# A change to a kernel

A Trainium2 kernel in Tile. Each change is traced through the code before it is run; then its result is given, and at the end why.

## The reference

~~~python
import jax, jax.numpy as jnp
from jax import lax
import numpy as np
D_MODEL = 1024
BATCH = 1
SEQ = 512
DEPTH = 1
DEC_BATCH = 1
DEC_SEQ = 64
PAST_LEN = 512
CHUNK = 64
D_A = D_MODEL
D_B = D_MODEL
CONV_A_WIDTH = 3
CONV_B_WIDTH = 31
D_FF = 2816
D_IN = 3 * D_A + 2 * D_B + 2 * D_MODEL
EPS = 1e-6
kernel_name = "hybrid_streaming_conv_encoder_step"
def rms_norm(x, g):
    xf = x.astype(jnp.float32)
    y = xf * lax.rsqrt(jnp.mean(xf * xf, axis=-1, keepdims=True) + EPS)
    return (y * g.astype(jnp.float32)).astype(x.dtype)
def layer_norm(x, g, b):
    xf = x.astype(jnp.float32)
    mu = jnp.mean(xf, axis=-1, keepdims=True)
    var = jnp.mean(jnp.square(xf - mu), axis=-1, keepdims=True)
    y = (xf - mu) * lax.rsqrt(var + EPS)
    return (y * g.astype(jnp.float32) + b.astype(jnp.float32)).astype(x.dtype)
def swiglu_ffn(x, w_gate_up, w_down):
    gate, up = jnp.split(x @ w_gate_up, 2, axis=-1)
    return (jax.nn.silu(gate) * up) @ w_down
def causal_depthwise_conv(x, hist, w):
    width = w.shape[0]
    xp = jnp.concatenate([hist.astype(x.dtype), x], axis=1)
    y = lax.conv_general_dilated(
        xp, w[:, None, :].astype(x.dtype), window_strides=(1,), padding="VALID",
        dimension_numbers=("NWC", "WIO", "NWC"), feature_group_count=x.shape[-1])
    new_hist = xp[:, xp.shape[1] - (width - 1):]
    return y, new_hist
def encoder_layer(x, hist_a, hist_b, ffn1_norm, ffn1_w_gate_up, ffn1_w_down, mix_norm, w_in,
                  conv_a_w, conv_b_w, conv_b_bias, conv_b_ln_g, conv_b_ln_b,
                  w_a_out, w_b_out, w_out, ffn2_norm, ffn2_w_gate_up, ffn2_w_down):
    x = x + 0.5 * swiglu_ffn(rms_norm(x, ffn1_norm), ffn1_w_gate_up, ffn1_w_down)
    h = rms_norm(x, mix_norm)
    p = h @ w_in
    cuts = [D_A, 2 * D_A, 3 * D_A, 3 * D_A + 2 * D_B, 3 * D_A + 2 * D_B + D_MODEL]
    a_b, a_c, a_v, b_u, gate_a, gate_b = jnp.split(p, cuts, axis=-1)
    a_conv, new_a = causal_depthwise_conv(a_c * a_v, hist_a, conv_a_w)
    y_a = (a_b * a_conv) @ w_a_out
    glu = b_u[..., :D_B] * jax.nn.sigmoid(b_u[..., D_B:])
    b_conv, new_b = causal_depthwise_conv(glu, hist_b, conv_b_w)
    b_act = jax.nn.silu(layer_norm(b_conv + conv_b_bias, conv_b_ln_g, conv_b_ln_b))
    y_b = b_act @ w_b_out
    merged = jax.nn.sigmoid(gate_a) * y_a + jax.nn.sigmoid(gate_b) * y_b
    x = x + merged @ w_out
    x = x + 0.5 * swiglu_ffn(rms_norm(x, ffn2_norm), ffn2_w_gate_up, ffn2_w_down)
    return x, new_a, new_b
def setup_inputs(seed: int = 0) -> dict:
    key = jax.random.key(seed)
    k = jax.random.split(key, 24)
    f32 = jnp.float32
    def nrm(kk, shape, scale):
        return jax.random.normal(kk, shape, f32) * scale
    def gain(kk, shape):
        return 1.0 + 0.02 * jax.random.normal(kk, shape, f32)
    L = DEPTH
    return {
        "x_prompt": nrm(k[0], (BATCH, SEQ, D_MODEL), 1.0),
        "x_sample": nrm(k[1], (DEC_BATCH, DEC_SEQ, D_MODEL), 1.0),
        "cache_conv_a": nrm(k[2], (L, DEC_BATCH, CONV_A_WIDTH - 1, D_A), 1.0),
        "cache_conv_b": nrm(k[3], (L, DEC_BATCH, CONV_B_WIDTH - 1, D_B), 1.0),
        "ffn1_norm": gain(k[4], (L, D_MODEL)),
        "ffn1_w_gate_up": nrm(k[5], (L, D_MODEL, 2 * D_FF), D_MODEL ** -0.5),
        "ffn1_w_down": nrm(k[6], (L, D_FF, D_MODEL), D_FF ** -0.5),
        "mix_norm": gain(k[7], (L, D_MODEL)),
        "w_in": nrm(k[8], (L, D_MODEL, D_IN), D_MODEL ** -0.5),
        "conv_a_w": nrm(k[9], (L, CONV_A_WIDTH, D_A), CONV_A_WIDTH ** -0.5),
        "conv_b_w": nrm(k[10], (L, CONV_B_WIDTH, D_B), CONV_B_WIDTH ** -0.5),
        "conv_b_bias": nrm(k[11], (L, D_B), 0.02),
        "conv_b_ln_g": gain(k[12], (L, D_B)),
        "conv_b_ln_b": nrm(k[13], (L, D_B), 0.02),
        "w_a_out": nrm(k[14], (L, D_A, D_MODEL), D_A ** -0.5),
        "w_b_out": nrm(k[15], (L, D_B, D_MODEL), D_B ** -0.5),
        "w_out": nrm(k[16], (L, D_MODEL, D_MODEL), D_MODEL ** -0.5),
        "ffn2_norm": gain(k[17], (L, D_MODEL)),
        "ffn2_w_gate_up": nrm(k[18], (L, D_MODEL, 2 * D_FF), D_MODEL ** -0.5),
        "ffn2_w_down": nrm(k[19], (L, D_FF, D_MODEL), D_FF ** -0.5),
        "final_norm": gain(k[20], (D_MODEL,)),
    }
def reference(x_prompt, x_sample, cache_conv_a, cache_conv_b, ffn1_norm, ffn1_w_gate_up,
              ffn1_w_down, mix_norm, w_in, conv_a_w, conv_b_w, conv_b_bias, conv_b_ln_g,
              conv_b_ln_b, w_a_out, w_b_out, w_out, ffn2_norm, ffn2_w_gate_up, ffn2_w_down,
              final_norm):
    xp, xs = x_prompt, x_sample
    pa, pb, sa, sb = [], [], [], []
    for l in range(DEPTH):
        w = (ffn1_norm[l], ffn1_w_gate_up[l], ffn1_w_down[l], mix_norm[l], w_in[l],
             conv_a_w[l], conv_b_w[l], conv_b_bias[l], conv_b_ln_g[l], conv_b_ln_b[l],
             w_a_out[l], w_b_out[l], w_out[l], ffn2_norm[l], ffn2_w_gate_up[l], ffn2_w_down[l])
        zero_a = jnp.zeros((xp.shape[0], CONV_A_WIDTH - 1, D_A), xp.dtype)
        zero_b = jnp.zeros((xp.shape[0], CONV_B_WIDTH - 1, D_B), xp.dtype)
        xp, hpa, hpb = encoder_layer(xp, zero_a, zero_b, *w)
        xs, hsa, hsb = encoder_layer(xs, cache_conv_a[l], cache_conv_b[l], *w)
        pa.append(hpa); pb.append(hpb); sa.append(hsa); sb.append(hsb)
    y_prompt = rms_norm(xp, final_norm)
    y_sample = rms_norm(xs, final_norm)
    new_conv_a_prompt = jnp.stack(pa, axis=0)
    new_conv_b_prompt = jnp.stack(pb, axis=0)
    new_conv_a_sample = jnp.stack(sa, axis=0)
    new_conv_b_sample = jnp.stack(sb, axis=0)
    return (y_prompt, y_sample, new_conv_a_prompt, new_conv_b_prompt, new_conv_a_sample, new_conv_b_sample)
_drawn_inputs = setup_inputs
def setup_inputs(seed=0):
    import zlib
    import numpy as np
    out = dict(_drawn_inputs(seed))
    spreads = {}
    factors = {'ffn1_norm': 4.79,
     'conv_b_bias': 5.01,
     'conv_b_ln_g': 46.387,
     'conv_b_ln_b': 45.075,
     'ffn2_norm': 8.0,
     'final_norm': 8.704,
     'cache_conv_a': 5.662}
    for name, (base, spread) in spreads.items():
        noise = np.random.default_rng([zlib.crc32(name.encode()), seed]).standard_normal(out[name].shape)
        drawn = base * np.exp(spread * noise) if base else spread * noise
        out[name] = __import__('jax').numpy.asarray(drawn.astype(out[name].dtype))
    for name, factor in factors.items():
        out[name] = (out[name] * factor).astype(out[name].dtype)
    return out
~~~

## The kernel

This version passes the check below.

~~~python
from contextlib import ExitStack, contextmanager
import concourse.bass as bass
import concourse.tile as tile
from concourse import mybir
from concourse._compat import with_exitstack
F32 = mybir.dt.float32
F32R = mybir.dt.float32r
I32 = mybir.dt.int32
AF = mybir.ActivationFunctionType
ALU = mybir.AluOpType
P = 128
D = 1024
KT = D // P
DFF = 2816
FT = DFF // P
SEQ = 512
DSEQ = 64
T = SEQ + DSEQ
H = T // 2
EPS = 1e-6
WA, WB = 3, 31
HA, HB = WA - 1, WB - 1
LA = HA + SEQ + HA + DSEQ
LB = HB + SEQ + HB + DSEQ
R_N1, R_NM, R_N2, R_NF = 0, 1, 2, 3
R_CA = 4
R_CB = R_CA + WA
R_BIAS = R_CB + WB
R_LG, R_LB = R_BIAS + 1, R_BIAS + 2
R_HA = R_LB + 1
R_HB = R_HA + HA
NPAR = R_HB + HB
NHIST = 2 * HB + 2 * HA
GROUPS = (range(0, FT // 2), range(FT // 2, FT))
LATE = range(5, KT)
FIRST_KS = (1, 3, 4)
FIRST_AT = (1, 3)
WARM = 10
@with_exitstack
def tile_encoder_step(
    ctx: ExitStack,
    tc: tile.TileContext,
    x, params, ffn1_gu, ffn1_dn, w_in, w_a_out, w_b_out, w_out, ffn2_gu, ffn2_dn,
    y, hist,
):
    nc = tc.nc
    cpool = ctx.enter_context(tc.tile_pool(name="cpool", bufs=1))
    wraw = ctx.enter_context(tc.tile_pool(name="wraw", bufs=3))
    wsp = ctx.enter_context(tc.tile_pool(name="wsp", bufs=3))
    act = ctx.enter_context(tc.tile_pool(name="act", bufs=42))
    conv = ctx.enter_context(tc.tile_pool(name="conv", bufs=KT))
    tmp = ctx.enter_context(tc.tile_pool(name="tmp", bufs=4))
    rpool = ctx.enter_context(tc.tile_pool(name="rpool", bufs=1))
    mmps = ctx.enter_context(tc.tile_pool(name="mmps", bufs=3, space=bass.MemoryType.PSUM))
    auxps = ctx.enter_context(tc.tile_pool(name="auxps", bufs=2, space=bass.MemoryType.PSUM))
    uid = [0]
    def nm(s):
        uid[0] += 1
        return f"{s}_{uid[0]}"
    def atile(dt=F32, n=T):
        return act.tile([P, LB], dt, tag="act", name=nm("act"))[:, :n]
    def ctile():
        return conv.tile([P, T], F32, tag="c", name=nm("c"))
    def ttile():
        return tmp.tile([P, T], F32, tag="tmp", name=nm("tmp"))
    def psum2():
        return mmps.tile([P, 2, 512], F32, tag="mm", name=nm("mm"))
    def halves(ap):
        return ap.rearrange("p (s n) -> p s n", s=2)
    def half(ap, s):
        return ap[:, s * H : (s + 1) * H]
    @contextmanager
    def background():
        at = tc.cur_priority
        tc.cur_priority = at + 1_000_000
        yield
        tc.cur_priority = at
    ones = cpool.tile([P, P], F32, tag="ones", name="ones")
    nc.gpsimd.memset(ones, 1.0)
    ones_r = cpool.tile([P, P], F32R, tag="ones_r", name="ones_r")
    eps = cpool.tile([P, 1], F32, tag="eps", name="eps")
    nc.gpsimd.memset(eps, EPS)
    prm_src = params.rearrange("p (r j) -> p r j", j=KT)
    gains = cpool.tile([P, R_CA, KT], F32, tag="gains", name="gains")
    nc.scalar.dma_start(gains, prm_src[:, :R_CA, :])
    prm = cpool.tile([P, NPAR - R_CA, KT], F32, tag="prm", name="prm")
    hst = cpool.tile([P, KT, NHIST], F32, tag="hst", name="hst")
    X = [cpool.tile([P, T], F32, tag=f"x{j}", name=f"x{j}") for j in range(KT)]
    def table(func):
        t = cpool.tile([P, 1], F32, tag="table", name=nm("table"))
        nc.scalar.activation(t, eps, func)
    table(AF.Silu)
    nc.scalar.copy(ones_r, ones)
    warm = auxps.tile([P, 512], F32, tag="aux", name="warm")
    for _ in range(WARM):
        nc.tensor.matmul(warm[:, :P], ones, ones, start=True, stop=True)
    def par(j, r, n=1):
        return gains[:, r : r + n, j] if r < R_CA else prm[:, r - R_CA : r - R_CA + n, j]
    class Stream:
        def __init__(self, ahead):
            self.src, self.ready, self.ahead, self.done = [], {}, ahead, 0
        def add(self, w, row0, k, col0, eng="dve", kept=False):
            ap = w[0, row0 : row0 + k * P, col0 : col0 + P].rearrange("(k p) n -> p k n", p=P)
            self.src.append((ap, k, eng, kept))
            return len(self.src) - 1
        def prep(self):
            n = self.done
            self.done += 1
            ap, k, eng, kept = self.src[n]
            raw = wraw.tile([P, KT, P], F32, tag="raw", name=nm("raw"))[:, :k, :]
            nc.sync.dma_start(raw, ap)
            if kept:
                hi, lo = (atile(F32R, k * P).rearrange("p (k n) -> p k n", n=P) for _ in range(2))
            else:
                hi, lo = (
                    wsp.tile([P, KT, P], F32R, tag=t, name=nm(t))[:, :k, :] for t in ("whi", "wlo")
                )
            nc.scalar.copy(hi, raw)
            e = nc.gpsimd if eng == "pool" else nc.vector
            e.tensor_tensor(lo, raw, hi.bitcast(F32), op=ALU.subtract)
            self.ready[n] = (hi, lo)
        def get(self, n):
            while self.done < min(len(self.src), n + 1 + self.ahead):
                self.prep()
            return self.ready.pop(n)
    ws = Stream(2)
    plan = {}
    def plan_tile(name, w, row0, ks, col0, **how):
        plan[name] = []
        for k in ks:
            plan[name].append(ws.add(w, row0, k, col0, **how))
            row0 += k * P
    FIRST = [("f1", "g", 0), ("f1", "u", 0), ("f1", "g", 1)]
    def gu_col(part, i):
        return i * P + (DFF if part == "u" else 0)
    def plan_ffn(f, gu, dn):
        for g, grp in enumerate(GROUPS):
            for i in grp:
                for part in "gu":
                    if (f, part, i) not in plan:
                        plan_tile((f, part, i), gu, 0, (KT,), gu_col(part, i))
            for j in range(KT):
                kept = f == "f2" and g == 1 and j in LATE
                plan_tile(
                    (f, "d", g, j), dn, grp[0] * P, (4, 4, 3) if kept else (6, 5), j * P, kept=kept
                )
    for name in FIRST:
        plan[name] = []
    row = 0
    for k in FIRST_KS:
        for name in FIRST:
            plan[name].append(ws.add(ffn1_gu, row, k, gu_col(*name[1:]), kept=True))
        row += k * P
    plan_ffn("f1", ffn1_gu, ffn1_dn)
    for j in range(KT):
        for b in (4, 3):
            plan_tile(("p", b, j), w_in, 0, (KT,), b * D + j * P)
    for j in range(KT):
        for b in (1, 2, 0):
            plan_tile(("p", b, j), w_in, 0, (KT,), b * D + j * P, eng="pool")
    for j in range(KT):
        plan_tile(("p", 5, j), w_in, 0, (KT,), 5 * D + j * P, eng="pool")
        plan_tile(("ya", j), w_a_out, 0, (KT,), j * P, eng="pool")
    for j in range(KT):
        plan_tile(("p", 6, j), w_in, 0, (KT,), 6 * D + j * P, eng="pool")
    for j in range(KT):
        plan_tile(("yb", j), w_b_out, 0, (KT,), j * P)
    for j in range(KT):
        plan_tile(("o", j), w_out, 0, (KT,), j * P)
    plan_ffn("f2", ffn2_gu, ffn2_dn)
    def mm(ps, w, kk, xs, first, last, parts=(0, 1)):
        (whi, wlo), (xh, xl) = w, xs
        for n, (a, b) in enumerate(((whi, xh), (whi, xl), (wlo, xh))):
            for s in parts:
                nc.tensor.matmul(
                    ps[:, s, :H], a[:, kk, :], half(b, s),
                    start=first and n == 0, stop=last and n == 2,
                )
    def chunks(name):
        got = []
        for n in plan[name]:
            w = ws.get(n)
            got += [(w, kk) for kk in range(ws.src[n][1])]
        return got
    early = {}
    def product(name, xs):
        if name in early:
            return early.pop(name)[:, :, :H]
        ps = psum2()
        k = 0
        for n in plan[name]:
            w = ws.get(n)
            for kk in range(ws.src[n][1]):
                mm(ps, w, kk, xs[k], k == 0, k == len(xs) - 1)
                k += 1
        return ps[:, :, :H]
    def split(v):
        hi, lo = atile(F32R), atile(F32R)
        nc.scalar.copy(hi, v)
        nc.vector.tensor_tensor(lo, v, hi.bitcast(F32), op=ALU.subtract)
        return hi, lo
    def split_scaled(v, g):
        hi, lo = atile(F32R), atile(F32R)
        nc.scalar.activation(hi, v, AF.Copy, scale=g)
        nc.vector.scalar_tensor_tensor(lo, v, g, hi.bitcast(F32), op0=ALU.mult, op1=ALU.subtract)
        return hi, lo
    class Sum:
        def __init__(self):
            self.acc = rpool.tile([P, T], F32, tag="acc", name=nm("acc"), bufs=2)
            self.n, self.last = 0, None
        def out(self):
            self.n += 1
            if self.n == 1:
                return self.acc
            self.last = ttile()
            return self.last
        def add(self, e):
            if 1 < self.n < KT:
                e.tensor_tensor(self.acc, self.acc, self.last, op=ALU.add)
        def square(self, v, adds, by=None):
            if by is nc.gpsimd:
                by.tensor_tensor(self.out(), v, v, op=ALU.mult)
            else:
                nc.scalar.activation(self.out(), v, AF.Square)
            self.add(adds)
        def plain(self, v):
            self.n += 1
            if self.n == 1:
                nc.gpsimd.tensor_copy(self.acc, v)
            elif self.n < KT:
                nc.gpsimd.tensor_tensor(self.acc, self.acc, v, op=ALU.add)
            else:
                self.last = v
        def total(self, s):
            p = auxps.tile([P, 512], F32, tag="aux", name=nm("aux"))[:, :H]
            nc.tensor.matmul(p, ones, half(self.acc, s), start=True, stop=False)
            nc.tensor.matmul(p, ones, half(self.last, s), start=False, stop=True)
            return p
    def rsqrt(out, a, scr):
        nc.vector.tensor_scalar(
            out.bitcast(I32), a.bitcast(I32), -0.5, 1597463007.0, op0=ALU.mult, op1=ALU.add
        )
        for _ in range(3):
            nc.vector.scalar_tensor_tensor(scr, out, -0.5, out, op0=ALU.mult, op1=ALU.mult)
            nc.vector.tensor_tensor(scr, scr, a, op=ALU.mult)
            nc.vector.scalar_tensor_tensor(out, scr, 1.5, out, op0=ALU.add, op1=ALU.mult)
    def rstd(total, parts=(0, 1)):
        a = ttile()
        r = rpool.tile([P, T], F32, tag="r", name=nm("r"), bufs=2)
        for s in parts:
            nc.vector.tensor_scalar(
                half(a, s), total.total(s), 1.0 / D, EPS, op0=ALU.mult, op1=ALU.add
            )
        span = slice(parts[0] * H, (parts[-1] + 1) * H)
        rsqrt(r[:, span], a[:, span], ttile()[:, span])
        return r
    ss = Sum()
    xg = []
    for j in range(KT):
        nc.sync.dma_start(X[j], x[j * P : (j + 1) * P, :])
        if j == 0:
            for _ in FIRST:
                ws.prep()
        xg.append(split_scaled(X[j], par(j, R_N1)))
        if j in FIRST_AT:
            for _ in FIRST:
                ws.prep()
    nc.sync.dma_start(prm, prm_src[:, R_CA:, :])
    for j in range(KT):
        ss.square(X[j], nc.vector, nc.scalar if j % 2 else nc.gpsimd)
    first = {name: psum2() for name in FIRST}
    firstw = {}
    for name in FIRST:
        firstw[name] = []
        for n in plan[name]:
            w = ws.ready.pop(n)
            firstw[name] += [(w, kk) for kk in range(ws.src[n][1])]
    for k in range(KT):
        if k == 5:
            R1 = rstd(ss)
        for name in FIRST:
            w, kk = firstw[name][k]
            mm(first[name], w, kk, xg[k], k == 0, k == KT - 1)
    early.update(first)
    def update(j, ps):
        nc.vector.scalar_tensor_tensor(halves(X[j]), ps, 0.5, halves(X[j]), op0=ALU.mult, op1=ALU.add)
    def ffn(f, xg, sums, finish, R=None):
        for g, grp in enumerate(GROUPS):
            hs = []
            for i in grp:
                t = ttile()
                ps = product((f, "g", i), xg)
                if R is None:
                    R = rstd(sums)
                nc.vector.tensor_tensor(halves(t), ps, halves(R), op=ALU.mult)
                nc.scalar.activation(t, t, AF.Silu)
                nc.gpsimd.tensor_tensor(t, t, R, op=ALU.mult)
                ps = product((f, "u", i), xg)
                nc.vector.tensor_tensor(halves(t), ps, halves(t), op=ALU.mult)
                hs.append(split(t))
            if g == 0:
                for j in range(KT):
                    update(j, product((f, "d", g, j), hs))
            else:
                finish(hs)
    def finish1(hs):
        for j in range(KT):
            update(j, product(("f1", "d", 1, j), hs))
            nxg.append(split_scaled(X[j], par(j, R_NM)))
            nss.square(X[j], nc.gpsimd)
    nss, nxg = Sum(), []
    ffn("f1", xg, ss, finish1, R1)
    ss, xg = nss, nxg
    def gated(name, xs, t, dst, h):
        ps = product(name, xs)
        for d0, s, n0, n in ((h, 0, 0, H), (h + H, 1, 0, SEQ - H), (2 * h + SEQ, 1, SEQ - H, DSEQ)):
            nc.vector.tensor_tensor(
                dst[:, d0 : d0 + n], ps[:, s, n0 : n0 + n], t[:, s * H + n0 : s * H + n0 + n],
                op=ALU.mult,
            )
    def history(dst, h, j, r_h, col):
        nc.gpsimd.memset(dst[:, :h], 0.0)
        nc.gpsimd.tensor_copy(dst[:, h + SEQ : 2 * h + SEQ], par(j, r_h, h))
    def keep_history(src, h, length, j, col):
        nc.gpsimd.tensor_copy(hst[:, j, col : col + h], src[:, SEQ : SEQ + h])
        nc.gpsimd.tensor_copy(hst[:, j, col + h : col + 2 * h], src[:, length - h : length])
    lnsum = Sum()
    R = None
    C = []
    for j in range(KT):
        t = ttile()
        ps = product(("p", 4, j), xg)
        if R is None:
            R = rstd(ss)
        nc.vector.tensor_tensor(halves(t), ps, halves(R), op=ALU.mult)
        nc.scalar.activation(t, t, AF.Sigmoid)
        nc.gpsimd.tensor_tensor(t, t, R, op=ALU.mult)
        G = atile(F32, LB)
        history(G, HB, j, R_HB, 0)
        gated(("p", 3, j), xg, t, G, HB)
        keep_history(G, HB, LB, j, 0)
        with background():
            N = LB - HB
            w = [
                conv.tile([P, LB], F32, tag="w", name=nm("w"), bufs=2)[:, :N] for _ in range(2)
            ]
            for k in range(WB):
                wk, gk, tap = w[k % 2], G[:, k : k + N], par(j, R_CB + k)
                if k == 0:
                    nc.vector.tensor_scalar(wk, gk, tap, par(j, R_BIAS), op0=ALU.mult, op1=ALU.add)
                elif k == 1:
                    nc.vector.tensor_scalar(wk, gk, tap, None, op0=ALU.mult)
                else:
                    nc.vector.scalar_tensor_tensor(wk, gk, tap, wk, op0=ALU.mult, op1=ALU.add)
            c = ctile()
            for o, i, n in ((0, 0, SEQ), (SEQ, HB + SEQ, DSEQ)):
                nc.vector.tensor_tensor(
                    c[:, o : o + n], w[0][:, i : i + n], w[1][:, i : i + n], op=ALU.add
                )
            lnsum.plain(c)
        C.append(c)
    AB = []
    R2 = rpool.tile([P, T], F32, tag="r2", name="r2")
    nc.gpsimd.tensor_tensor(R2, R, R, op=ALU.mult)
    for j in range(KT):
        t = ttile()
        ps = product(("p", 1, j), xg)
        nc.vector.tensor_tensor(halves(t), ps, halves(R2), op=ALU.mult)
        G = atile(F32, LA)
        history(G, HA, j, R_HA, 2 * HB)
        gated(("p", 2, j), xg, t, G, HA)
        keep_history(G, HA, LA, j, 2 * HB)
        N = LA - HA
        w = atile(F32, N)
        nc.scalar.activation(w, G[:, 0:N], AF.Copy, scale=par(j, R_CA))
        for k in range(1, WA):
            nc.vector.scalar_tensor_tensor(
                w, G[:, k : k + N], par(j, R_CA + k), w, op0=ALU.mult, op1=ALU.add
            )
        ps = product(("p", 0, j), xg)
        a = ttile()
        nc.vector.tensor_tensor(halves(a), ps, halves(R), op=ALU.mult)
        for o, i, n in ((0, 0, SEQ), (SEQ, HA + SEQ, DSEQ)):
            nc.vector.tensor_tensor(a[:, o : o + n], a[:, o : o + n], w[:, i : i + n], op=ALU.mult)
        AB.append(split(a))
    nc.scalar.dma_start(hist.rearrange("(j p) n -> p j n", p=P), hst)
    M, SGB, BA = [], [], []
    def center():
        mu = ttile()
        for s in range(2):
            nc.scalar.mul(half(mu, s), lnsum.total(s), 1.0 / D)
        var = Sum()
        for j in range(KT):
            nc.vector.tensor_tensor(C[j], C[j], mu, op=ALU.subtract)
            var.square(C[j], nc.vector if j % 2 else nc.gpsimd)
        return var
    def swish(j, RL):
        nc.vector.tensor_tensor(C[j], C[j], RL, op=ALU.mult)
        t = ttile()
        nc.scalar.activation(t, C[j], AF.Sigmoid, scale=par(j, R_LG), bias=par(j, R_LB))
        nc.vector.tensor_scalar(C[j], C[j], par(j, R_LG), par(j, R_LB), op0=ALU.mult, op1=ALU.add)
        nc.vector.tensor_tensor(t, t, C[j], op=ALU.mult)
        BA.append(split(t))
    for j in range(KT):
        if j == KT - 3:
            var = center()
        t = ttile()
        ps = product(("p", 5, j), xg)
        nc.vector.tensor_tensor(halves(t), ps, halves(R), op=ALU.mult)
        nc.scalar.activation(t, t, AF.Sigmoid)
        ps = product(("ya", j), AB)
        m = atile()
        nc.vector.tensor_tensor(halves(m), ps, halves(t), op=ALU.mult)
        M.append(m)
    RL = rstd(var)
    for j in range(KT):
        sg = atile()
        ps = product(("p", 6, j), xg)
        nc.vector.tensor_tensor(halves(sg), ps, halves(R), op=ALU.mult)
        nc.scalar.activation(sg, sg, AF.Sigmoid)
        SGB.append(sg)
        if 2 <= j < 7:
            swish(j - 2, RL)
    for j in range(5, KT):
        swish(j, RL)
    MS = []
    for j in range(KT):
        ps = product(("yb", j), BA)
        nc.vector.tensor_tensor(halves(SGB[j]), ps, halves(SGB[j]), op=ALU.mult)
        nc.vector.tensor_tensor(M[j], M[j], SGB[j], op=ALU.add)
        MS.append(split(M[j]))
    ss = Sum()
    xg = []
    for j in range(KT):
        ps = product(("o", j), MS)
        nc.vector.tensor_tensor(halves(X[j]), ps, halves(X[j]), op=ALU.add)
        xg.append(split_scaled(X[j], par(j, R_N2)))
        ss.square(X[j], nc.gpsimd)
    def finish2(hs):
        fsum = Sum()
        for j in range(LATE[0]):
            update(j, product(("f2", "d", 1, j), hs))
            fsum.square(X[j], nc.gpsimd)
        late = {}
        ydst = y.rearrange("(q a p) t -> q p a t", a=2, p=P)
        for s in range(2):
            fsum.n = LATE[0]
            for j in LATE:
                if s == 0:
                    late[j] = chunks(("f2", "d", 1, j))
                ps = psum2()
                for k, (w, kk) in enumerate(late[j]):
                    mm(ps, w, kk, hs[k], k == 0, k == len(hs) - 1, parts=(s,))
                xj = half(X[j], s)
                nc.vector.scalar_tensor_tensor(xj, ps[:, s, :H], 0.5, xj, op0=ALU.mult, op1=ALU.add)
                sq = half(fsum.out(), s)
                nc.scalar.activation(sq, xj, AF.Square)
                if j < KT - 1:
                    nc.gpsimd.tensor_tensor(half(fsum.acc, s), half(fsum.acc, s), sq, op=ALU.add)
            ys = []
            for q in range(KT // 2):
                yt = atile()
                for a in range(2):
                    nc.scalar.activation(
                        half(yt, a), half(X[2 * q + a], s), AF.Copy, scale=par(2 * q + a, R_NF)
                    )
                ys.append(yt)
            RF = half(rstd(fsum, (s,)), s)
            for q, yt in enumerate(ys):
                e = nc.gpsimd if q == 1 else nc.vector
                for a in range(2):
                    e.tensor_tensor(half(yt, a), half(yt, a), RF, op=ALU.mult)
                d = nc.scalar if q % 2 else nc.sync
                d.dma_start(ydst[q, :, :, s * H : (s + 1) * H], halves(yt))
    ffn("f2", xg, ss, finish2)
_WEIGHTS = [
    'ffn1_w_gate_up', 'ffn1_w_down', 'w_in', 'w_a_out', 'w_b_out', 'w_out', 'ffn2_w_gate_up',
    'ffn2_w_down',
]
def kernel(**inputs):
    import numpy as _np
    import concourse.bacc as _bacc
    import concourse.tile as _tile
    from concourse import mybir as _mybir
    from concourse.bass_utils import run_bass_kernel_spmd as _run
    def rows(name):
        return _np.asarray(inputs[name]).reshape(-1, D)
    x = _np.ascontiguousarray(_np.concatenate([rows('x_prompt'), rows('x_sample')]).T)
    params = _np.concatenate([rows(n) for n in (
        'ffn1_norm', 'mix_norm', 'ffn2_norm', 'final_norm', 'conv_a_w', 'conv_b_w', 'conv_b_bias',
        'conv_b_ln_g', 'conv_b_ln_b', 'cache_conv_a', 'cache_conv_b')])
    params = _np.ascontiguousarray(
        params.reshape(NPAR, KT, P).transpose(2, 0, 1)).reshape(P, NPAR * KT)
    nc = _bacc.Bacc("TRN2", target_bir_lowering=False, num_devices=1)
    arrays, args = {}, []
    given = {'x': x, 'params': params}
    given.update((n, _np.ascontiguousarray(inputs[n])) for n in _WEIGHTS)
    for name, a in given.items():
        arrays[f"in_{name}_dram"] = a
        args.append(nc.dram_tensor(f"in_{name}_dram", a.shape, _mybir.dt.from_np(a.dtype), kind="ExternalInput").ap())
    for name, shape in (("y", (D, T)), ("hist", (D, NHIST))):
        args.append(nc.dram_tensor(f"out_{name}_dram", shape, F32, kind="ExternalOutput").ap())
    with _tile.TileContext(nc) as tc:
        tile_encoder_step(tc, *args)
    r = _run(nc, [arrays], core_ids=[0]).results[0]
    y = _np.ascontiguousarray(r["out_y_dram"].T)
    hist = _np.ascontiguousarray(r["out_hist_dram"].T)[None, None]
    b, a = 2 * HB, 2 * HB + HA
    return (
        y[None, :SEQ], y[None, SEQ:],
        hist[:, :, b:a], hist[:, :, :HB], hist[:, :, a:], hist[:, :, HB:b],
    )
~~~

## The check

Each version is built for the chip and then run in the instruction-level simulator with its race detector on. The run must end, and the outputs must be finite and agree with the reference within bounds. A version can fail by a data race, a semaphore race, a deadlock, NaN or inf, wrong values, a read of memory that it has not written, or a refusal by the build. The simulator fills memory that was never written with NaN and refuses most reads of bytes that still belong to an earlier tile. Tile gives a tile its slot at its first write; tiles of one tag take their slots in the order in which the code first writes them, while other ready work may be reordered; a deadlock over slots is found when the kernel is built.

## Change 1, to the kernel above

~~~diff
--- before.py
+++ after.py
@@ -36,6 +36,7 @@
 FIRST_KS = (1, 3, 4)
 FIRST_AT = (1, 3)
 WARM = 10
+POOL_TAPS = 11
 @with_exitstack
 def tile_encoder_step(
     ctx: ExitStack,
@@ -47,7 +48,7 @@
     cpool = ctx.enter_context(tc.tile_pool(name="cpool", bufs=1))
     wraw = ctx.enter_context(tc.tile_pool(name="wraw", bufs=3))
     wsp = ctx.enter_context(tc.tile_pool(name="wsp", bufs=3))
-    act = ctx.enter_context(tc.tile_pool(name="act", bufs=42))
+    act = ctx.enter_context(tc.tile_pool(name="act", bufs=38))
     conv = ctx.enter_context(tc.tile_pool(name="conv", bufs=KT))
     tmp = ctx.enter_context(tc.tile_pool(name="tmp", bufs=4))
     rpool = ctx.enter_context(tc.tile_pool(name="rpool", bufs=1))
@@ -157,12 +158,12 @@
             plan_tile(("p", b, j), w_in, 0, (KT,), b * D + j * P)
     for j in range(KT):
         for b in (1, 2, 0):
-            plan_tile(("p", b, j), w_in, 0, (KT,), b * D + j * P, eng="pool")
-    for j in range(KT):
-        plan_tile(("p", 5, j), w_in, 0, (KT,), 5 * D + j * P, eng="pool")
-        plan_tile(("ya", j), w_a_out, 0, (KT,), j * P, eng="pool")
-    for j in range(KT):
-        plan_tile(("p", 6, j), w_in, 0, (KT,), 6 * D + j * P, eng="pool")
+            plan_tile(("p", b, j), w_in, 0, (KT,), b * D + j * P)
+    for j in range(KT):
+        plan_tile(("p", 5, j), w_in, 0, (KT,), 5 * D + j * P)
+        plan_tile(("ya", j), w_a_out, 0, (KT,), j * P)
+    for j in range(KT):
+        plan_tile(("p", 6, j), w_in, 0, (KT,), 6 * D + j * P)
     for j in range(KT):
         plan_tile(("yb", j), w_b_out, 0, (KT,), j * P)
     for j in range(KT):
@@ -327,6 +328,47 @@
     lnsum = Sum()
     R = None
     C = []
+    pool_taps, dve_taps = [], []
+    def taps_of(j, G):
+        N = LB - HB
+        w = []
+        def tap(k):
+            gk, t = G[:, k : k + N], par(j, R_CB + k)
+            n = k - POOL_TAPS
+            if k == 0:
+                w.append(conv.tile([P, LB], F32, tag="wp", name=nm("wp"), bufs=2)[:, :N])
+                nc.scalar.activation(w[0], gk, AF.Identity, scale=t, bias=par(j, R_BIAS))
+            elif n < 0:
+                v = conv.tile([P, LB], F32, tag="pt", name=nm("pt"), bufs=2)[:, :N]
+                nc.scalar.activation(v, gk, AF.Copy, scale=t)
+                nc.gpsimd.tensor_tensor(w[0], w[0], v, op=ALU.add)
+            elif n < 2:
+                w.append(conv.tile([P, LB], F32, tag="w", name=nm("w"), bufs=2)[:, :N])
+                if n == 0:
+                    nc.vector.scalar_tensor_tensor(w[1], gk, t, w[0], op0=ALU.mult, op1=ALU.add)
+                else:
+                    nc.vector.tensor_scalar(w[2], gk, t, None, op0=ALU.mult)
+            else:
+                v = w[1 + n % 2]
+                nc.vector.scalar_tensor_tensor(v, gk, t, v, op0=ALU.mult, op1=ALU.add)
+        def total():
+            c = ctile()
+            for o, i, n in ((0, 0, SEQ), (SEQ, HB + SEQ, DSEQ)):
+                nc.vector.tensor_tensor(
+                    c[:, o : o + n], w[1][:, i : i + n], w[2][:, i : i + n], op=ALU.add
+                )
+            lnsum.plain(c)
+            C.append(c)
+        for k in range(WB):
+            (pool_taps if k < POOL_TAPS else dve_taps).append((j, lambda k=k: tap(k)))
+        dve_taps.append((j, total))
+    def fill(dve=4, pool=3):
+        for _ in range(min(pool, len(pool_taps))):
+            pool_taps.pop(0)[1]()
+        for _ in range(min(dve, len(dve_taps))):
+            if pool_taps and pool_taps[0][0] <= dve_taps[0][0]:
+                break
+            dve_taps.pop(0)[1]()
     for j in range(KT):
         t = ttile()
         ps = product(("p", 4, j), xg)
@@ -335,37 +377,21 @@
         nc.vector.tensor_tensor(halves(t), ps, halves(R), op=ALU.mult)
         nc.scalar.activation(t, t, AF.Sigmoid)
         nc.gpsimd.tensor_tensor(t, t, R, op=ALU.mult)
+        fill()
         G = atile(F32, LB)
         history(G, HB, j, R_HB, 0)
         gated(("p", 3, j), xg, t, G, HB)
         keep_history(G, HB, LB, j, 0)
-        with background():
-            N = LB - HB
-            w = [
-                conv.tile([P, LB], F32, tag="w", name=nm("w"), bufs=2)[:, :N] for _ in range(2)
-            ]
-            for k in range(WB):
-                wk, gk, tap = w[k % 2], G[:, k : k + N], par(j, R_CB + k)
-                if k == 0:
-                    nc.vector.tensor_scalar(wk, gk, tap, par(j, R_BIAS), op0=ALU.mult, op1=ALU.add)
-                elif k == 1:
-                    nc.vector.tensor_scalar(wk, gk, tap, None, op0=ALU.mult)
-                else:
-                    nc.vector.scalar_tensor_tensor(wk, gk, tap, wk, op0=ALU.mult, op1=ALU.add)
-            c = ctile()
-            for o, i, n in ((0, 0, SEQ), (SEQ, HB + SEQ, DSEQ)):
-                nc.vector.tensor_tensor(
-                    c[:, o : o + n], w[0][:, i : i + n], w[1][:, i : i + n], op=ALU.add
-                )
-            lnsum.plain(c)
-        C.append(c)
-    AB = []
+        taps_of(j, G)
+        fill()
     R2 = rpool.tile([P, T], F32, tag="r2", name="r2")
     nc.gpsimd.tensor_tensor(R2, R, R, op=ALU.mult)
+    AB = []
     for j in range(KT):
         t = ttile()
         ps = product(("p", 1, j), xg)
         nc.vector.tensor_tensor(halves(t), ps, halves(R2), op=ALU.mult)
+        fill()
         G = atile(F32, LA)
         history(G, HA, j, R_HA, 2 * HB)
         gated(("p", 2, j), xg, t, G, HA)
@@ -377,12 +403,14 @@
             nc.vector.scalar_tensor_tensor(
                 w, G[:, k : k + N], par(j, R_CA + k), w, op0=ALU.mult, op1=ALU.add
             )
+        fill()
         ps = product(("p", 0, j), xg)
         a = ttile()
         nc.vector.tensor_tensor(halves(a), ps, halves(R), op=ALU.mult)
         for o, i, n in ((0, 0, SEQ), (SEQ, HA + SEQ, DSEQ)):
             nc.vector.tensor_tensor(a[:, o : o + n], a[:, o : o + n], w[:, i : i + n], op=ALU.mult)
         AB.append(split(a))
+        fill()
     nc.scalar.dma_start(hist.rearrange("(j p) n -> p j n", p=P), hst)
     M, SGB, BA = [], [], []
     def center():
@@ -402,26 +430,33 @@
         nc.vector.tensor_tensor(t, t, C[j], op=ALU.mult)
         BA.append(split(t))
     for j in range(KT):
-        if j == KT - 3:
+        fill(6)
+        if j == KT - 1:
+            fill(len(dve_taps), len(pool_taps))
             var = center()
         t = ttile()
         ps = product(("p", 5, j), xg)
         nc.vector.tensor_tensor(halves(t), ps, halves(R), op=ALU.mult)
         nc.scalar.activation(t, t, AF.Sigmoid)
         ps = product(("ya", j), AB)
-        m = atile()
+        if j < KT - 2:
+            m = atile()
+        else:
+            m = conv.tile([P, LB], F32, tag="w", name=nm("w"), bufs=2)[:, :T]
         nc.vector.tensor_tensor(halves(m), ps, halves(t), op=ALU.mult)
         M.append(m)
-    RL = rstd(var)
-    for j in range(KT):
+        fill(6)
+    for j in range(KT):
+        if j == 2:
+            RL = rstd(var)
         sg = atile()
         ps = product(("p", 6, j), xg)
         nc.vector.tensor_tensor(halves(sg), ps, halves(R), op=ALU.mult)
         nc.scalar.activation(sg, sg, AF.Sigmoid)
         SGB.append(sg)
-        if 2 <= j < 7:
-            swish(j - 2, RL)
-    for j in range(5, KT):
+        if j >= 3:
+            swish(j - 3, RL)
+    for j in range(KT - 3, KT):
         swish(j, RL)
     MS = []
     for j in range(KT):
~~~

### Trace

1. The diff, hunk by hunk.
 - `POOL_TAPS = 11` is a new constant.
 - Pool `act` goes from 42 to 38 slots of `[P, LB]`, with LB = 636 fp32 = 2544 B.
 - The plans for `("p",1|2|0|5|6)` and `ya` lose `eng="pool"`, so their `lo` subtract moves to the vector engine.
 - `taps_of` and `fill` are new. They use tags `wp` (2), `pt` (2) and `w` (2) in `conv`, and lists `pool_taps` and `dve_taps`.
 - The first mixer loop loses the `background()` convolution and gains `taps_of(j, G)` and two `fill()` calls.
 - The second loop gains three `fill()` calls.
 - The third loop gains `fill(6)` twice, `center()` moves to j = 7, and M[6], M[7] move to tag `w`.
 - `rstd(var)` moves to j = 2 of the fourth loop, and swish lags by three.

2. Space. Four slots leave `act` and four slots of the same shape (`wp`, `pt`) enter `conv`: 4·2544 B against 4·2544 B, and any padding is equal. The SBUF total does not change, and no PSUM tile is added.

3. Are the convolution values right? Per j, tap 0 writes `w[0]` as G·t + bias. Taps 1..10 make `v` on ACT and add it on GpSimd. Tap 11 (n = 0) appends `w[1]` = G·t + `w[0]`. Tap 12 appends `w[2]` = G·t. For n = 2..19, `w[1 + n % 2]` alternates, n = 19 hitting `w[2]`. `total` adds `w[1]` and `w[2]`. That gives 31 taps and one bias. `lambda k=k` binds k, while j, G, w belong to each `taps_of` call. The sum is only reassociated in fp32.

4. Are the operands legal? `AF.Identity` takes `[P,1]` scale and bias pointers, the form `swish` already gives to Sigmoid; the Trainium skill lists identity-type functions as filler in every table set. The GpSimd add has SBUF operands only. Nothing here meets a rule against it.

5. Can a DVE tap be emitted before `w[0]` is complete? `fill` pops pool taps first, then stops if `pool_taps[0][0] <= dve_taps[0][0]`. Call 1 (end of j = 0) pops 3 of 11. Call 4 reaches 12, so the head is j = 1 and four DVE entries of j = 0 follow. The guard closes this.

6. Drain rate. DVE entries total 8·21 = 168, at 4 per call from call 4. The first loop has 15 effective calls, the second 24. After call 39, 144 are emitted, so G[0..5] are finished and G[6] is partly done. The third loop emits 6 per call: 150 (G[6] done), 156, 162, 168. All are out by the end of its j = 1, so `center()` at j = 7 sees eight entries in C and `lnsum.last` set.

7. Act slots through the mixer. First loop: xg 16 + 8 G = 24. Second loop, j = 7: xg 16 + AB 14 + G and w 2 + two unfinished LB tiles = 34. Third loop: xg 16 + AB 16 + one G + m0 = 34 at j = 0; with G gone, M[0..5] bring it to 38 exactly. M[6] and M[7] take the two `w` slots, whose last convolution user has been emitted by j = 1. Fourth loop: at SGB[7], xg 16 + M 6 + SGB 8 + BA 8 (swish 0..3) = 38. xg is then dead, so BA[4..7] fit. The `yb` phase starts at 6 + 8 + 16 = 30 and peaks near 34.

8. The `wp` tag. `wp` of j = 7 is tap 78 of the pool list, written in call 26. The reader that frees `wp` of j = 5 is DVE entry 106, in call 30. So the code writes the third tile before the release of the first. Is that a cycle? The blocked instruction is the Identity for j = 7. Entry 106 needs G[5], `wp` of j = 5 and a `w` slot freed by j = 4's `total`, none of which depends on j = 7. The `pt` tiles stuck behind it belong to j = 7 too. Since other ready work may be reordered, this resolves as a delay.

9. Act slots in the two FFNs. f1 start: 9 kept chunks · 2 + xg 16 = 34. Groups have 11 tiles, so hs 22 + xg 16 = 38. `finish1`: hs 22 + nxg 16 = 38. f2 groups: 38 again.

10. `finish2` exceeds this. LATE = 5, 6, 7 with three kept chunks each gives 18 tiles; hs gives 22; the sum is 40 against 38. `late[j]` and hs are all read again at s = 1, so in plain code order chunk 3 of `late[7]` finds no slot.

11. Does step 10 close into a deadlock? Chunks 1 and 2 of `late[7]` fit (22 + 12 + 4 = 38). The PSUM tile of (s = 0, j = 7) therefore gets its first write from chunk 1. The PSUM tile of (s = 1, j = 5) may then be written: `mmps` has 3 slots, and that of (0, 5) is freed by its DVE evacuation. Matmuls (1, 5) need only hs and `late[5]`, which are present. Running them frees six act slots, enough for chunk 3 and then the four `yt`. Nothing in (1, 5) needs an act or tmp tile. The two accumulations sit in different PSUM tiles, hence different banks, so the interleaving clears no foreign bits. It is a stall resolved by reordering, provided the scheduler moves ready matmuls past blocked ones, which the stated rule allows.

12. Other moved reads. `var.last` is one of four `tmp` slots until `rstd(var)`. The j = 7 `t`, then `a` and the scratch, make four at most; `mu` is dead after `center`. Tag `r` holds R and RL only, and `acc` holds `lnsum` and `var`. `rstd(var)` at j = 2 precedes `swish(0)` at j = 3. The swishes cover 0..4 inside the loop, then 5, 6, 7, so BA stays in order.

13. Weighing. Values, space, guards and mixer slots close. The riskiest places are the slot orders of steps 8 and 10, above all the kept weights needing 40 of 38 slots. The line that closes it is `mm(ps, w, kk, hs[k], ..., parts=(s,))` for s = 1, j = 5, ready while chunk 3 waits. A build deadlock is the main alternative; a pass is the likelier forecast.

Verdict before the run: it passes the check (chance of passing: 72 in 100).

### Result

The version passed the check.

## Why change 1 passed

A near version gave wrong values:

~~~text
output 0 (1, 512, 1024): relative error 2.325e-01 (under 2e-2 is asked for); farthest at (0, 382, 426): 0.9297166466712952 for -10.569268226623535
output 1 (1, 64, 1024): relative error 2.486e-01 (under 2e-2 is asked for); farthest at (0, 17, 890): 1.5538923740386963 for -9.425622940063477
output 2 (1, 1, 2, 1024): relative error 1.347e-06 (under 2e-2 is asked for); farthest at (0, 0, 0, 527): -3.1118674278259277 for -3.1118760108947754
output 3 (1, 1, 30, 1024): relative error 1.054e-06 (under 2e-2 is asked for); farthest at (0, 0, 9, 438): -0.44284865260124207 for -0.4428520202636719
[cut]
~~~

From that version to this one:

~~~diff
--- before.py
+++ after.py
@@ -361,11 +361,13 @@
             C.append(c)
         for k in range(WB):
-            (pool_taps if k < POOL_TAPS else dve_taps).append(lambda k=k: tap(k))
-        dve_taps.append(total)
+            (pool_taps if k < POOL_TAPS else dve_taps).append((j, lambda k=k: tap(k)))
+        dve_taps.append((j, total))
     def fill(dve=4, pool=3):
         for _ in range(min(pool, len(pool_taps))):
-            pool_taps.pop(0)()
+            pool_taps.pop(0)[1]()
         for _ in range(min(dve, len(dve_taps))):
-            dve_taps.pop(0)()
+            if pool_taps and pool_taps[0][0] <= dve_taps[0][0]:
+                break
+            dve_taps.pop(0)[1]()
     for j in range(KT):
         t = ttile()
~~~

The code decides this: `tap(11)` reads `w[0]` once, through `nc.vector.scalar_tensor_tensor(w[1], gk, t, w[0], ...)`, so taps 0..10 must all be emitted before it. Tile orders accesses as the code emits them; a GpSimd add emitted after that read still runs, safely ordered, and its result is never used.

The line that keeps this right is `if pool_taps and pool_taps[0][0] <= dve_taps[0][0]: break`. With three pool pops per call, tile 0 has 3, 6, 9, then 12 popped, and its vector taps start only in the fourth non-empty call.

The near version lacks that line. Its first non-empty call emits taps 0, 1, 2 and then taps 11 to 14, so channel tile 0 loses taps 3 to 10. Tile 1's tap 11 comes in the sixth such call with 18 pool taps popped, so taps 7 to 10 are lost. From tile 2 on the pool list is ahead. The bytes are always written and ordered, so the failure is finite wrong values.

The message fits: outputs 0 and 1 are off by 2.325e-01 and 2.486e-01, as layer norm and `w_b_out` spread two bad tiles over every column, while outputs 2 and 3 agree to about 1e-6, because `keep_history` copies from `G`, which the taps only read.

On a chip. No chip run of this version is shown, and a pass in the simulator leaves that open.

The trace in hindsight. Step 5 decided it: it asked whether a vector tap can precede a complete `w[0]` and closed that with the guard, the very line the near version lacks. One sentence of step 11 is too wide: "Nothing in (1, 5) needs an act or tmp tile" holds for the matmuls, which are what free `late[5]`, but the same pass takes a tmp tile at `sq = half(fsum.out(), s)`. The recount agrees: 144 of 168 vector entries after 39 non-empty calls, 38 act slots at the mixer peaks, 40 wanted in `finish2`.

Steps 8 and 10 left slot order as the main doubt and leaned on the stated reordering of ready work. The build and run settle that neither order deadlocks. In step 8 the same inversion already starts at j = 5: its `wp` write and the freeing read of j = 3 both fall in call 19, with the pool pop first.

To carry over. When one accumulation is split over two deferred instruction lists drained at different rates, count the pops per call and find the line that keeps the handover read behind the last add; Tile orders what is emitted and does not restore the intended order.
